# A change to a kernel

A Trainium2 kernel in raw Bass. Each change is traced through the code before it is run; then its result is given, and at the end why.

## The inputs

From the reference program:

~~~python
D_MODEL = 1024
BATCH = 1
SEQ = 1024
DEPTH = 1
DEC_BATCH = 8
DEC_SEQ = 4
PAST_LEN = 2048
PAGE_SIZE = 128
D_MIX = D_MODEL
D_RNN = D_MIX // 2
D_ATTN = D_MIX - D_RNN
N_RNN_BLOCKS = 8
RNN_BLOCK = D_RNN // N_RNN_BLOCKS
CONV_WIDTH = 4
LRU_C = 8.0
N_HEADS = 8
HEAD_DIM = D_ATTN // N_HEADS
DILATED_PATTERNS = ((128, 1), (512, 4), (2048, 16))
CLASS_BLOCK = 128
MAX_WINDOW = max(w for w, _ in DILATED_PATTERNS)
D_IN = 2 * D_RNN + 3 * D_ATTN
N_KEYS = 128
N_EXPERTS = N_KEYS * N_KEYS
PEER_HEADS = 8
PEER_QDIM = 256
PEER_HALF = PEER_QDIM // 2
PEER_TOPK = 16
PEER_TOKEN_BLOCK = 256
EPS = 1e-6
kernel_name = 'hymba_rglru_dilated_peer_step'
_drawn_inputs = setup_inputs
def setup_inputs(seed: int = 0) -> dict:
    key = jax.random.key(seed)
    ks = jax.random.split(key, 24)
    f32 = jnp.float32
    def nrm(k, shape, scale):
        return jax.random.normal(k, shape, f32) * scale
    win_buf = min(MAX_WINDOW, PAST_LEN)
    a0 = jax.random.uniform(ks[10], (DEPTH, D_RNN), f32, 0.9, 0.999)
    return {
        'x_prompt': nrm(ks[0], (BATCH, SEQ, D_MODEL), 1.0),
        'x_sample': nrm(ks[1], (DEC_BATCH, DEC_SEQ, D_MODEL), 1.0),
        'cache_k': nrm(ks[2], (DEPTH, DEC_BATCH, win_buf, N_HEADS, HEAD_DIM), 1.0),
        'cache_v': nrm(ks[3], (DEPTH, DEC_BATCH, win_buf, N_HEADS, HEAD_DIM), 1.0),
        'state_conv': nrm(ks[4], (DEPTH, DEC_BATCH, CONV_WIDTH - 1, D_RNN), 1.0),
        'state_h': nrm(ks[5], (DEPTH, DEC_BATCH, D_RNN), 0.5),
        'g_mix': 1.0 + nrm(ks[6], (DEPTH, D_MODEL), 0.05),
        'w_in': nrm(ks[7], (DEPTH, D_MODEL, D_IN), D_MODEL ** -0.5),
        'conv_w': nrm(ks[8], (DEPTH, CONV_WIDTH, D_RNN), CONV_WIDTH ** -0.5),
        'conv_b': nrm(ks[9], (DEPTH, D_RNN), 0.02),
        'w_a': nrm(ks[11], (DEPTH, N_RNN_BLOCKS, RNN_BLOCK, RNN_BLOCK), RNN_BLOCK ** -0.5),
        'b_a': nrm(ks[12], (DEPTH, D_RNN), 0.02),
        'w_x': nrm(ks[13], (DEPTH, N_RNN_BLOCKS, RNN_BLOCK, RNN_BLOCK), RNN_BLOCK ** -0.5),
        'b_x': nrm(ks[14], (DEPTH, D_RNN), 0.02),
        'lru_lambda': jnp.log(a0) - jnp.log1p(-a0),
        'g_rnn_out': 1.0 + nrm(ks[15], (DEPTH, D_RNN), 0.05),
        'g_attn_out': 1.0 + nrm(ks[16], (DEPTH, D_ATTN), 0.05),
        'w_out': nrm(ks[17], (DEPTH, D_MIX, D_MODEL), D_MIX ** -0.5),
        'g_ffn': 1.0 + nrm(ks[18], (DEPTH, D_MODEL), 0.05),
        'w_query': nrm(ks[19], (DEPTH, D_MODEL, PEER_HEADS * PEER_QDIM), D_MODEL ** -0.5),
        'sub_keys': nrm(ks[20], (DEPTH, PEER_HEADS, 2, N_KEYS, PEER_HALF), PEER_HALF ** -0.5),
        'expert_u': nrm(ks[21], (DEPTH, N_EXPERTS, D_MODEL), D_MODEL ** -0.5),
        'expert_v': nrm(ks[22], (DEPTH, N_EXPERTS, D_MODEL), PEER_HEADS ** -0.5),
        'g_final': 1.0 + nrm(ks[23], (D_MODEL,), 0.05),
    }
def setup_inputs(seed=0):
    import zlib
    import numpy as np
    out = dict(_drawn_inputs(seed))
    spreads = {}
    factors = {'b_a': 6.64, 'b_x': 6.214}
    for name, (base, spread) in spreads.items():
        noise = np.random.default_rng([zlib.crc32(name.encode()), seed]).standard_normal(out[name].shape)
        drawn = base * np.exp(spread * noise) if base else spread * noise
        out[name] = __import__('jax').numpy.asarray(drawn.astype(out[name].dtype))
    for name, factor in factors.items():
        out[name] = (out[name] * factor).astype(out[name].dtype)
    return out
~~~

## The kernel

This version passes the check below. Parts that the changes do not touch are left out, as marked.

~~~python
import math
from contextlib import ExitStack
from collections import namedtuple
from itertools import accumulate
import concourse.bass as bass
from concourse import mybir
F32, BF16, I32, U32 = mybir.dt.float32, mybir.dt.bfloat16, mybir.dt.int32, mybir.dt.uint32
ALU, ACT, AX = mybir.AluOpType, mybir.ActivationFunctionType, mybir.AxisListType
EPS = 1e-6
P = 128
HALF = 512
D = 1024
KC = D // P
DR = 512
CC = DR // P
SEQ, DB, DT = 1024, 8, 4
NS = DB * DT
NTOK = SEQ + NS
PT = SEQ // P
# ... lines 20 to 26 left out
R_CONVW, R_CONVB, R_BA, R_BX, R_LAM, R_GRNN, R_GATT, R_GMIX, R_GFFN, R_SCONV = 0, 4, 5, 6, 7, 8, 9, 10, 12, 14
R_SH = R_SCONV + DB * (CW - 1)
N_ROWS = R_SH + DB
class Shop:
    def __init__(self, nc, ctx, stage, last=True):
        self.nc, self.ctx, self.stage, self.sems, self.last = nc, ctx, stage, [], last
# ... lines 33 to 35 left out
        for n, (held, sem) in enumerate(self.sems):
# ... lines 37 to 39 left out
        for held, sem in self.sems:
# ... lines 41 to 45 left out
    def sem(self, name):
        held = self.nc.semaphore(f"{self.stage}_{name}")
        self.sems.append((held, held.__enter__()))
        return self.sems[-1][1]
def cols(tile, rows=P):
    return bass.ds(tile * P, rows)
class Constants:
    def __init__(self, nc, a, c, far, s, take, turned):
# ... lines 54 to 56 left out
        self.rows_landed, self.blocks_landed, self.gates_stored = (
            s.sem(x) for x in ("rows_landed", "blocks_landed", "gates_stored"))
# ... lines 59 to 65 stand in the diff
                (R_GMIX, a["g_mix"][0].rearrange("(r e) -> r e", e=DR)),
                (R_GFFN, a["g_ffn"][0].rearrange("(r e) -> r e", e=DR)),
# ... lines 68 to 73 stand in the diff
            for half in range(2):
                sp.dma_start(blocks[64 * half:64 * half + 64, g, :, 64 * half:64 * half + 64],
                             a[w][0].rearrange("(t two) i o -> two i t o", two=2)[half]).then_inc(self.blocks_landed, 16)
# ... lines 77 to 106 left out
    def act(self, act):
        act.wait_ge(self.params_ready, 1)
        act.wait_ge(self.step, 1)
        self.nc.scalar.activation(self.c.w2[:], self.c.w1[:], ACT.Exp, scale=-1.0).then_inc(self.exp_done, 1)
    def dve(self, dve):
        nc, c, n = self.nc, self.c, [0]
        def then(ins):
            n[0] += 1
            ins.then_inc(self.step, 1)
            dve.wait_ge(self.step, n[0])
        dve.wait_ge(self.turned_ready, 1)
        nc.vector.tensor_copy(c.par[:, :, 0:N_ROWS], self.turned[:, :, 0:N_ROWS]).then_inc(self.params_ready, 1)
        dve.wait_ge(self.params_ready, 1)
        lam = c.par[:, :, R_LAM]
        then(nc.vector.scalar_tensor_tensor(out=c.w1[:], in0=lam, scalar=-1.0, in1=lam, op0=ALU.mult, op1=ALU.max))
        for g, r in ((c.g_mix, R_GMIX), (c.g_ffn, R_GFFN)):
            then(nc.vector.tensor_copy(g[:].rearrange("p (r t) -> p r t", t=CC),
                                       c.par[:, :, r:r + 2].rearrange("p t r -> p r t")))
# ... lines 125 to 127 left out
    def take(self, name, shape, dt=F32):
        count = math.prod(shape[1:])
        words = count // 2 if dt is BF16 else count
        view = self.whole[0:shape[0], self.used:self.used + words]
        self.used += words
        assert self.used <= self.whole.shape[1], (name, self.used)
        if dt is not F32:
            view = view.bitcast(dt)
        if len(shape) == 3:
            view = view.rearrange("p (a n) -> p a n", a=shape[1])
        if len(shape) == 4:
            view = view.rearrange("p (a b n) -> p a b n", a=shape[1], b=shape[2])
        return view
Stage = namedtuple("Stage", "pool sp pe act dve")
class Doorway:
# ... lines 143 to 147 left out
    def leave(self, eng):
        eng.sem_inc(self.left, 1)
# ... lines 150 to 152 left out
    def act(self, eng, m):
        pass
    def dve(self, eng, m):
        pass
    def sp(self, eng, m):
        pass
# ... lines 159 to 161 left out
    def __init__(self, tok, first, last, cost, lead=0):
        self.tok, self.first, self.last = tok, first + lead, last
# ... lines 164 to 170 left out
    def act(self, eng, m):
        self.tok.act_to(eng, self.upto(m))
    def dve(self, eng, m):
        self.tok.dve_to(eng, self.upto(m))
    def sp(self, eng, m):
        self.tok.sp_to(eng, self.upto(m))
# ... lines 177 to 180 left out
        self.router, self.last = router, last
# ... lines 182 to 186 left out
    def act(self, eng, m):
        self.router.act_to(eng, self.upto(m))
    def dve(self, eng, m):
        if m < 0:
            self.router.dve_begin(eng)
        self.router.dve_to(eng, self.upto(m))
    def sp(self, eng, m):
        pass
    def pool(self, eng):
        self.router.pool_begin(eng)
class Ring:
    def __init__(self, s, banks):
        self.banks, self.size = banks, len(banks)
        self.made = s.sem("made")
        self.free = [s.sem(f"free{i}") for i in range(self.size)]
    def bank(self, n):
        return self.banks[n % self.size]
    def freed(self, n):
        return self.free[n % self.size]
    def room(self, eng, n):
        if n >= self.size:
            eng.wait_ge(self.freed(n), n // self.size)
    def filled(self, eng, n):
        eng.wait_ge(self.made, n + 1)
    def emptied(self, eng, n):
        eng.wait_ge(self.freed(n), n // self.size + 1)
# ... lines 213 to 218 left out
class Masks:
    def __init__(self, nc, c, far, s, take_held, take):
        self.nc, self.c, self.far = nc, c, far
        self.mult, self.bias = take_held("mult", [P, SEQ]), take_held("bias", [P, SEQ])
        self.s_mult, self.s_bias = take("s_mult", [NS, c.SK]), take("s_bias", [NS, c.SK])
        self.n_mult, self.n_bias = take("n_mult", [NS, DB, NS]), take("n_bias", [NS, DB, NS])
# ... lines 225 to 230 stand in the diff
        nc, c, dist = self.nc, self.c, self.dist
        nc.gpsimd.iota(self.jrow[:, 0:1], pattern=[[0, 1]], base=0, channel_multiplier=1).then_inc(self.iota_ready, 1)
        nc.gpsimd.iota(dist[:, 0:SEQ], pattern=[[-1, SEQ]], base=SEQ - P, channel_multiplier=1).then_inc(self.iota_ready, 1)
        pool.wait_ge(self.mask_done, 1)
        nc.gpsimd.iota(dist[0:NS, 0:HALF], pattern=[[-1, 4], [-4, P]], base=HALF,
                       channel_multiplier=0).then_inc(self.iota_ready, 1)
        nc.gpsimd.iota(dist[0:NS, HALF:c.SK], pattern=[[-1, 4], [-16, c.OLD]], base=PAST,
                       channel_multiplier=0).then_inc(self.iota_ready, 1)
# ... lines 239 to 246 stand in the diff
            ins.then_inc(self.step, 1)
            dve.wait_ge(self.step, n[0])
        def multiplicity(rows, width, out):
            di, bi, df, tm = (x[0:rows, 0:width] for x in (dist, bits, near, even))
            then(nc.vector.tensor_copy(df, di))
            then(nc.vector.tensor_scalar(out, df, 128.0, None, ALU.is_le))
            for dil, win in ((4, 512.0), (16, 2048.0)):
                then(nc.vector.tensor_single_scalar(bi, di, dil - 1, ALU.bitwise_and))
                then(nc.vector.tensor_copy(tm, bi))
                then(nc.vector.tensor_single_scalar(tm, tm, 0.0, ALU.is_equal))
                then(nc.vector.scalar_tensor_tensor(out=tm, in0=df, scalar=win, in1=tm, op0=ALU.is_le, op1=ALU.mult))
                then(nc.vector.tensor_tensor(out, out, tm, ALU.add))
# ... lines 259 to 268 stand in the diff
        for k, (width, out) in enumerate(((c.SK, self.s_mult), (DB * NS, new_mult))):
            dve.wait_ge(self.iota_ready, 4 + k)
            df = near[0:NS, 0:width]
            then(nc.vector.tensor_copy(df, dist[0:NS, 0:width]))
            then(nc.vector.tensor_scalar(df, df, self.jf[:, 0:1], None, ALU.add))
            then(nc.vector.tensor_copy(dist[0:NS, 0:width], df))
            multiplicity(NS, width, out)
            if k == 0:
                dve.sem_inc(self.mask_done, 1)
        then(nc.vector.tensor_scalar(even[0:NS, 0:DB * NS], df, self.jf[:, 0:1], None, ALU.is_le))
        then(nc.vector.tensor_tensor(new_mult, new_mult, even[0:NS, 0:DB * NS], ALU.mult))
        bias_of(self.s_bias, self.s_mult)
        bias_of(new_bias, new_mult)
        dve.sem_inc(self.kept, 1)
    def sp(self, sp):
        sp.wait_ge(self.mask_done, 1)
        for x, whole in enumerate((self.mult, self.bias)):
            sp.dma_start(self.far.mask[x], whole).then_inc(self.stored, 16)
        sp.wait_ge(self.kept, 1)
        for x, (some, new) in enumerate(((self.s_mult, self.n_mult), (self.s_bias, self.n_bias))):
            for b in range(DB):
                rows = slice(NS * (b % 4), NS * (b % 4) + NS)
                sp.dma_start(self.far.s_mask[x, b // 4, rows, 0:self.c.SK], some).then_inc(self.stored, 16)
                sp.dma_start(self.far.s_mask[x, b // 4, rows, self.c.SK:], new[:, b, :]).then_inc(self.stored, 16)
    def sp_end(self, sp):
        sp.wait_ge(self.stored, 16 * (2 + 4 * DB))
def project(nc, a, c, far, ctx, door, stage, tiles, take, banks, pace_of, first_things=None, masks=None, weights=None, here=None):
    NT = len(tiles)
    sample = tiles[-1] == PT
    first = tiles[0] == 0
    TP = (NT - 1) * P if sample else NT * P
    T = TP + (NS if sample else 0)
    base = tiles[0] * P
    size = lambda k: NS if tiles[k] == PT else P
# ... lines 303 to 306 left out
    at, cost = {}, []
    def place(key, weight):
        at[key] = len(at)
        cost.append(weight)
    for k in range(NT):
        for x in range(2):
            place(("N", k, x), 2)
# ... lines 314 to 323 left out
    if sample:
        place("L", 2)
# ... lines 326 to 347 stand in the diff
    xc_ready, a_done, gx_ready, root_done, gelu_done, c_done = (
        s.sem(x) for x in ("xc_ready", "a_done", "gx_ready", "root_done", "gelu_done", "c_done"))
    step, turned_in, q_ready, k_ready = s.sem("step"), s.sem("turned_in"), s.sem("q_ready"), s.sem("k_ready")
    y_stored, q_stored, k_stored = s.sem("y_stored"), s.sem("q_stored"), s.sem("k_stored")
    v_kept, k_kept = s.sem("v_kept"), s.sem("k_kept")
    v_out, k_out = ([s.sem(f"{x}_out{i}") for i in range(2)] for x in "vk")
    last_ready, last_out = s.sem("last_ready"), s.sem("last_out")
    span = lambda k: slice(k * P, k * P + size(k))
    over = slice(base, base + T)
    def pool_part(pool):
        pace.pool(pool)
        if first_things:
            first_things.pool(pool)
            first_things.pool_selectors(pool)
        if masks:
# ... lines 363 to 372 stand in the diff
                ring.filled(sp, at[kind, t, NCH - 1])
            sp.dma_start(w[:, o % 3, :], a["w_in_tiles"][o]).then_inc(w_landed[o % 3], 16)
        door.enter(sp)
# ... lines 376 to 382 stand in the diff
            first_things.sp_keep(sp)
        sp.dma_start(wgate, far.wgate).then_inc(wgate_landed, 16)
        pace.sp(sp, -1)
        n = 0
        for k in range(NT):
# ... lines 388 to 395 stand in the diff
                for ch in range(NCH):
# ... lines 397 to 402 left out
                if kind == "k" and t and not here:
# ... lines 404 to 408 left out
            if not here:
# ... lines 410 to 415 left out
        for k in range(NT):
# ... lines 417 to 428 left out
            sp.dma_start(dst, k_tok[0:rows, k % 2, :]).then_inc(k_out[k % 2], 16)
# ... lines 430 to 437 left out
        for sem in (k_stored,) if here else (y_stored, q_stored, k_stored):
# ... lines 439 to 442 left out
        if masks:
            masks.sp_end(sp)
    def pe_part(pe):
        if first_things:
            first_things.pe(pe)
        pace.pe(pe, -1)
        door.enter(pe)
        for k in range(NT):
            rows = size(k)
            for x in range(2):
                n = at["N", k, x]
# ... lines 454 to 460 stand in the diff
        pe.wait_ge(turned_in, 2 * NT)
        for t in range(CC):
            for o, kind in enumerate(KINDS):
                use = 4 * t + o
                pe.wait_ge(w_landed[use % 3], 16 * (use // 3 + 1))
                for ch, (lo, hi) in enumerate(CHUNKS):
                    n = at[kind, t, ch]
                    ring.room(pe, n)
                    for k in range(KC):
                        last = nc.tensor.matmul(ring.bank(n)[:, 0:hi - lo], w[:, use % 3, k * P:(k + 1) * P], xnT[:, k, lo:hi],
# ... lines 471 to 485 left out
        for k in range(NT):
# ... lines 487 to 495 left out
            for j in range(CC):
                last = nc.tensor.transpose(ring.bank(n)[0:rows, j * P:(j + 1) * P], kT[:, j, span(k)], c.ident[:])
            last.then_inc(ring.made, 1)
            pace.pe(pe, n)
        if sample:
# ... lines 501 to 503 left out
            for j in range(CC):
                last = nc.tensor.transpose(ring.bank(n)[0:36, j * P:(j + 1) * P], last_in[:, j, :], c.ident[:])
            last.then_inc(ring.made, 1)
            pace.pe(pe, n)
        ring.filled(pe, len(at) - 1)
# ... lines 509 to 529 stand in the diff
                pace.act(act, n)
                ring.filled(act, n)
                last = nc.scalar.activation(dst[:, lo:hi], ring.bank(n)[:, 0:hi - lo], ACT.Copy).then_inc(ring.freed(n), 1)
        def kept(kind, t):
            for ch in range(NCH):
                ring.emptied(act, at[kind, t, ch])
        def decay(t):
            for ch in range(NCH):
                ring.emptied(act, at["G", t, 0, ch])
            nc.scalar.activation(th, gr, ACT.Tanh, scale=c.coef[:, 1, t:t + 1]).then_inc(a_done, 1)
            act.wait_ge(a_done, 2 * t + 1)
            nc.scalar.activation(gr, gr, ACT.Exp, scale=c.coef[:, 0, t:t + 1]).then_inc(a_done, 1)
        def gelu(t):
            kept("g", t)
            nc.scalar.activation(gate[:, t % 2, :], gate[:, t % 2, :], ACT.Gelu_apprx_tanh).then_inc(gelu_done, 1)
# ... lines 545 to 552 stand in the diff
        for k in range(NT):
            if k + 1 < NT:
                square(k + 1)
# ... lines 556 to 561 stand in the diff
            keep(xr_of(t), "x", t)
            if t:
# ... lines 564 to 569 left out
            if t == 0:
                act.wait_ge(sq_done, NT)
            if t >= 2 and not here:
# ... lines 573 to 575 left out
            act.sem_inc(q_ready, 1)
            if t:
                root(t - 1)
            keep(kT[:, t, :], "k", t)
            kept("k", t)
            act.sem_inc(k_ready, 1)
            for g, (buf, row) in enumerate(((gr, R_BA), (gi, R_BX))):
                for ch, (lo, hi) in enumerate(CHUNKS):
# ... lines 584 to 588 left out
                    nc.scalar.activation(buf[:, lo:hi], ring.bank(n)[:, 0:hi - lo], ACT.Sigmoid,
                                         bias=c.par[:, t, row:row + 1]).then_inc(ring.freed(n), 1)
        decay(CC - 1)
        gelu(CC - 1)
        for k in range(NT):
            if k == 2:
                root(CC - 1)
            rows, n = size(k), at["V", k]
            pace.act(act, n)
            ring.filled(act, n)
            if k >= 2 and not here:
                act.wait_ge(v_out[k % 2], 16 * (k // 2))
            nc.scalar.activation(v_of(k), ring.bank(n)[0:rows, :], ACT.Copy).then_inc(ring.freed(n), 1)
            ring.emptied(act, n)
            act.sem_inc(v_kept, 1)
# ... lines 604 to 607 left out
    def dve_part(dve):
# ... lines 609 to 611 left out
            ins.then_inc(step, 1)
            dve.wait_ge(step, done[0])
# ... lines 614 to 623 stand in the diff
            nc.vector.tensor_tensor(xnT[:, 4 * x:4 * x + 4, span(k)],
                                    ring.bank(n).rearrange("p (j n) -> p j n", j=4)[:, :, 0:rows],
# ... lines 626 to 628 left out
            dve.sem_inc(turned_in, 1)
        wts = lambda t, j: c.par[:, t, R_CONVW + j:R_CONVW + j + 1]
        def conv(t):
# ... lines 632 to 634 left out
            then(nc.vector.tensor_scalar(xc[:, 0:TP], z[:, 0:TP], wts(t, CW - 1), c.par[:, t, R_CONVB:R_CONVB + 1],
                                         ALU.mult, ALU.add))
            for j in range(CW - 2, -1, -1):
                d = CW - 1 - j
                then(nc.vector.scalar_tensor_tensor(out=xc[:, d:TP], in0=z[:, 0:TP - d], scalar=wts(t, j),
                                                    in1=xc[:, d:TP], op0=ALU.mult, op1=ALU.add))
# ... lines 641 to 659 left out
            dve.sem_inc(xc_ready, 1)
# ... lines 661 to 670 left out
        def scan(t):
            dve.wait_ge(root_done, t + 1)
            then(nc.vector.tensor_tensor(gi, gi, th, ALU.mult))
            start = 0.0 if first else c.last[:, t:t + 1]
            then(nc.vector.tensor_tensor_scan(th[:, 0:TP], gr[:, 0:TP], gi[:, 0:TP], start, ALU.mult, ALU.add))
            if sample:
                v = lambda x: x[:, TP:T].rearrange("p (b w) -> p b w", b=DB)
                prev = c.par[:, t, R_SH:R_SH + DB]
                for j in range(DT):
                    then(nc.vector.tensor_tensor(v(th)[:, :, j], v(gr)[:, :, j], prev, ALU.mult))
                    then(nc.vector.tensor_tensor(v(th)[:, :, j], v(th)[:, :, j], v(gi)[:, :, j], ALU.add))
                    prev = v(th)[:, :, j]
                then(nc.vector.tensor_copy(last_in[:, t, 27:28], th[:, TP - 1:TP]))
                then(nc.vector.tensor_copy(last_in[:, t, 28:36], prev))
            else:
                then(nc.vector.tensor_copy(c.last[:, t:t + 1], th[:, TP - 1:TP]))
            dve.wait_ge(gelu_done, t + 1)
            then(nc.vector.tensor_tensor(xr_of(t), th, gate[:, t % 2, :], ALU.mult))
            dve.sem_inc(c_done, 1)
# ... lines 690 to 709 stand in the diff
                gated(t - 1)
            pass_over("g", t)
# ... lines 712 to 715 left out
            pass_over("k", t)
            if t:
# ... lines 718 to 723 stand in the diff
            rows, n = size(k), at["K", k]
            pace.dve(dve, at["V", k])
# ... lines 726 to 728 left out
            ring.filled(dve, n)
            if k >= 2:
                dve.wait_ge(k_out[k % 2], 16 * (k // 2))
            nc.vector.tensor_copy(k_tok[0:rows, k % 2, :], ring.bank(n)[0:rows, :]).then_inc(ring.freed(n), 1)
            ring.emptied(dve, n)
            dve.sem_inc(k_kept, 1)
        if sample:
            n = at["L"]
            pace.dve(dve, n)
            ring.filled(dve, n)
            nc.vector.tensor_copy(last_rows, ring.bank(n)[0:36, :]).then_inc(ring.freed(n), 1)
            ring.emptied(dve, n)
            dve.sem_inc(last_ready, 1)
        door.leave(dve)
    return Stage(pool_part, sp_part, pe_part, act_part, dve_part)
def coefficients(nc, c, dve, then):
    w1, w2, w3 = c.w1, c.w2, c.w3
    lam = c.par[:, :, R_LAM]
    then(nc.vector.tensor_scalar(w3[:], w2[:], 2.0, None, ALU.add))
    then(nc.vector.reciprocal(w1[:], w3[:]))
    then(nc.vector.tensor_tensor(w2[:], w2[:], w1[:], ALU.mult))
    then(nc.vector.tensor_tensor(w3[:], w2[:], w2[:], ALU.mult))
    then(nc.vector.tensor_scalar(w1[:], w3[:], 1.0 / 17, 1.0 / 15, ALU.mult, ALU.add))
    for k in (13, 11, 9, 7, 5, 3, 1):
        then(nc.vector.tensor_tensor(w1[:], w1[:], w3[:], ALU.mult))
        then(nc.vector.tensor_scalar(w1[:], w1[:], 1.0 / k, None, ALU.add))
    then(nc.vector.tensor_tensor(w1[:], w1[:], w2[:], ALU.mult))
    then(nc.vector.tensor_scalar(w3[:], lam, -1.0, 0.0, ALU.mult, ALU.max))
    then(nc.vector.scalar_tensor_tensor(out=w3[:], in0=w1[:], scalar=2.0, in1=w3[:], op0=ALU.mult, op1=ALU.add))
    then(nc.vector.tensor_scalar(c.coef[:, 0, :], w3[:], -LRU_C, None, ALU.mult))
    then(nc.vector.tensor_scalar(c.coef[:, 1, :], w3[:], LRU_C, None, ALU.mult))
def attend(nc, a, c, far, ctx, door, stage, tiles, yaT, take, banks, pace_of, here=None, masks=None, fetch=None, weights=None):
    PAIRS, NT, LAG_T, LAG_O = HEADS // 2, len(tiles), 2, 3
    KL, DUOS = (tiles[-1] + 1) * P, HEADS // 2 * len(tiles)
# ... lines 763 to 765 left out
    at = {}
# ... lines 767 to 779 left out
    ring = Ring(s, banks)
    if here:
        k_of, q_of = (lambda p: here.k[:, p, :]), (lambda p: here.q[:, p, :])
        v_of = lambda p, b, h: here.v[:, b, P * p + HD * h:P * p + HD * h + HD]
        mult, bias = masks.mult[:, SEQ - KL:SEQ], masks.bias[:, SEQ - KL:SEQ]
    else:
        kT, qT = take("kT", [P, 2, KL]), take("qT", [P, 2, NT * P])
        v = take("v_pair", [P, 2, KL // P, 2 * HD])
        mult, bias = take("mult_in", [P, KL]), take("bias_in", [P, KL])
# ... lines 789 to 792 left out
    stat = take("stat_a", [P, 4, 8])
# ... lines 794 to 798 left out
    top_ready, exp_done, den_ready, rden_ready, p_ready = (
        s.sem(x) for x in ("top_ready", "exp_done", "den_ready", "rden_ready", "p_ready"))
# ... lines 801 to 804 left out
    def sp_part(sp):
# ... lines 806 to 816 left out
        sp.dma_start(bias, far.mask[1, :, SEQ - KL:SEQ]).then_inc(masks_landed, 16)
        sp.dma_start(mult, far.mask[0, :, SEQ - KL:SEQ]).then_inc(masks_landed, 16)
# ... lines 819 to 893 left out
    def act_part(act):
        def exps(d, h):
# ... lines 896 to 898 left out
            nc.scalar.activation(held(d, h), logits[:, h, 0:length(d)], ACT.Exp, scale=SCALE,
                                 bias=of(d, h, 2)).then_inc(exp_done, 1)
        def norm(d, h):
            act.wait_ge(rden_ready, 2 * d + h + 1)
            nc.scalar.activation(held(d, h), held(d, h), ACT.Copy, scale=of(d, h, 4)).then_inc(p_ready, 1)
        def keep(d, h, x):
# ... lines 905 to 908 left out
            nc.scalar.activation(slot(d, h, x)[:, 0:hi - lo], ring.bank(n)[:, 0:hi - lo],
                                 ACT.Copy).then_inc(ring.freed(n), 1)
# ... lines 911 to 913 left out
        for k in range(DUOS + LAG_O):
# ... lines 915 to 929 left out
            if k >= LAG_O:
# ... lines 931 to 933 left out
                nc.scalar.activation(yaT[:, d // NT, d % NT * P:d % NT * P + P], ring.bank(at["O", d])[:, 0:P],
                                     ACT.Copy).then_inc(ring.freed(at["O", d]), 1)
        ring.emptied(act, at["O", DUOS - 1])
        door.leave(act)
    def dve_part(dve):
        def tops(d, h, x):
            n, (lo, hi) = at["S", d, h, x], chunks(d)[x]
            ring.filled(dve, n)
            if x == 0 and d:
                dve.wait_ge(exp_done, 2 * (d - 1) + h + 1)
# ... lines 944 to 946 left out
            nc.vector.tensor_tensor_reduce(out=logits[:, h, lo:hi], in0=ring.bank(n)[:, 0:hi - lo],
                                           in1=bias[:, edge + lo:edge + hi], scale=1.0,
                                           scalar=of(d, h, x - 1) if x else -3e38, op0=ALU.add,
                                           op1=ALU.max, accum_out=of(d, h, x)).then_inc(ring.freed(n), 1)
# ... lines 951 to 954 left out
        def weigh(d, h):
            dve.wait_ge(exp_done, 2 * d + h + 1)
            nc.vector.tensor_tensor_reduce(out=held(d, h), in0=held(d, h), in1=mult[:, KL - length(d):KL], scale=1.0,
                                           scalar=0.0, op0=ALU.mult, op1=ALU.add,
                                           accum_out=of(d, h, 3)).then_inc(den_ready, 1)
            dve.wait_ge(den_ready, 2 * d + h + 1)
            nc.vector.reciprocal(of(d, h, 4), of(d, h, 3)).then_inc(rden_ready, 1)
# ... lines 962 to 988 left out
def attend_sample(nc, a, c, far, ctx, door, yaT, col0, take, banks, pace_of):
    OLD, SK, NW = c.OLD, c.SK, c.SK + NS
    ROUNDS, G, CH, VR = DB // 4, 4, 9, 3
    at = {}
# ... lines 993 to 997 left out
    ring = Ring(s, banks)
# ... lines 999 to 1001 left out
    mult, bias = take("mult_s", [P, ROUNDS, NW]), take("bias_s", [P, ROUNDS, NW])
    logits, prob = take("logits_s", [P, NW]), take("prob_s", [P, NW])
    probT, o_tok, stat = take("probT_s", [P, CH, P]), take("o_tok", [P, DR]), take("stat_s", [P, 8])
# ... lines 1005 to 1008 left out
    zeroed, q_ready, top_ready, exp_done, den_ready, rden_ready = (
        s.sem(x) for x in ("zeroed", "q_ready", "top_ready", "exp_done", "den_ready", "rden_ready"))
# ... lines 1011 to 1016 left out
    def sp_part(sp):
# ... lines 1018 to 1022 left out
        def load_values(r, t):
# ... lines 1024 to 1026 left out
            src = a["cache_v_near"][r, t] if t < 4 else a["cache_v_old"][r, t - 4]
            sp.dma_start(vbuf[0:width(t), use % VR], src).then_inc(v_landed[use % VR], 16)
        door.enter(sp)
        sp.dma_start(qs, far.z[1].rearrange("j p n -> p j n")[:, :, SEQ:NTOK]).then_inc(small_landed, 16)
        sp.dma_start(ks, far.z[2].rearrange("j p n -> p j n")[:, :, SEQ:NTOK]).then_inc(small_landed, 16)
# ... lines 1032 to 1034 left out
        sp.dma_start(bias, far.s_mask[1].rearrange("r p n -> p r n")).then_inc(masks_landed, 16)
# ... lines 1036 to 1132 left out
    def act_part(act):
# ... lines 1134 to 1136 left out
        for r in range(ROUNDS):
# ... lines 1138 to 1143 left out
            nc.scalar.activation(prob, logits, ACT.Exp, scale=SCALE, bias=stat[:, 2:3]).then_inc(exp_done, 1)
            for x, (lo, hi) in enumerate(turns):
# ... lines 1146 to 1152 left out
                nc.scalar.activation(probT[0:rows, lo:hi, :].rearrange("p t n -> p (t n)"),
                                     ring.bank(n)[0:rows, 0:(hi - lo) * P], ACT.Copy).then_inc(ring.freed(n), 1)
# ... lines 1155 to 1162 left out
            nc.scalar.activation(o_tok, ring.bank(n), ACT.Copy, scale=stat[:, 4:5]).then_inc(ring.freed(n), 1)
            ring.emptied(act, n)
            act.sem_inc(o_ready, 1)
# ... lines 1166 to 1168 left out
    def dve_part(dve):
# ... lines 1170 to 1181 left out
        for r in range(ROUNDS):
# ... lines 1183 to 1187 left out
            if r:
                dve.wait_ge(exp_done, r)
            nc.vector.tensor_tensor_reduce(out=logits[:, 0:HALF], in0=ring.bank(new), in1=bias[:, r, 0:HALF], scale=1.0,
                                           scalar=-3e38, op0=ALU.add, op1=ALU.max,
                                           accum_out=stat[:, 0:1]).then_inc(ring.freed(new), 1)
            ring.filled(dve, old)
            ring.emptied(dve, new)
            nc.vector.tensor_tensor_reduce(out=logits[:, HALF:NW], in0=ring.bank(old)[:, 0:NW - HALF],
                                           in1=bias[:, r, HALF:NW], scale=1.0, scalar=stat[:, 0:1], op0=ALU.add,
                                           op1=ALU.max, accum_out=stat[:, 1:2]).then_inc(ring.freed(old), 1)
            ring.emptied(dve, old)
            nc.vector.tensor_scalar(stat[:, 2:3], stat[:, 1:2], -SCALE, None, ALU.mult).then_inc(top_ready, 1)
            dve.wait_ge(exp_done, r + 1)
            nc.vector.tensor_tensor_reduce(out=prob, in0=prob, in1=mult[:, r, :], scale=1.0, scalar=0.0, op0=ALU.mult,
                                           op1=ALU.add, accum_out=stat[:, 3:4]).then_inc(den_ready, 1)
# ... lines 1203 to 1205 left out
            nc.vector.reciprocal(stat[:, 4:5], stat[:, 3:4]).then_inc(rden_ready, 1)
# ... lines 1207 to 1213 left out
            for half in range(2):
                rows = slice(HD * half, HD * half + HD)
                for j in range(CC):
                    src = ring.bank(n)[rows, j * P:(j + 1) * P].rearrange("p (g h w) -> p g h w", g=G, w=DT)[:, :, 2 * j + half, :]
# ... lines 1218 to 1223 left out
class OutWeights:
# ... lines 1225 to 1229 left out
    def scale(self, pool, c):
# ... lines 1231 to 1234 left out
    def load_piece(self, sp, i):
        g, j = divmod(i, CC)
        if i == 0:
            sp.dma_start(self.g_row, self.a["g_ffn"].to_broadcast((P, D))).then_inc(self.landed[2], 16)
        lo = g * DR + j * P
        sp.dma_start((self.rnn, self.att)[g][:, j, :], self.a["w_out"][0, lo:lo + P, :]).then_inc(self.landed[g], 16)
def merge(nc, a, c, far, ctx, door, stage, tiles, yaT, take, banks, pace_of, here=None, weights=None, after_first=None):
    NT = len(tiles)
    LAG_R, LAG_N = 1, 2
    rows_of_tile = lambda k: NS if tiles[k] == PT else P
    at = {}
# ... lines 1246 to 1256 left out
    ring = Ring(s, banks)
    held = weights or OutWeights(s, a, take)
    w_rnn, w_att, g_row = held.rnn, held.att, held.g_row
    x_in, x2 = take("x_in2", [P, 2, D]), take("x2", [P, 2, D])
    xn, xf = take("xn2", [P, D]), take("xf", [P, 2, D])
    sq, xt = take("sq", [P, 2 * CC, P]), take("xt_out", [P, KC, P])
    yr = None if here else take("y_rnn", [P, 3, CC, P])
    stat, nothing = take("stat_m", [P, 2, 16]), take("nothing", [P, KC, P - NS]) if tiles[-1] == PT else None
    y_landed = [s.sem(f"y_landed{i}") for i in range(3)]
    x_landed, x2_stored = ([s.sem(f"{x}{i}") for i in range(2)] for x in ("x_landed", "x2_stored"))
    rnn_scaled, att_scaled = held.scaled
    sq_ready, ms_ready, rt_done, r_ready, x2_half, x2_ready = (
        s.sem(x) for x in ("sq_ready", "ms_ready", "rt_done", "r_ready", "x2_half", "x2_ready"))
    sqb_done, msb_ready, rtb_done, rb_ready, xn_ready = (
        s.sem(x) for x in ("sqb_done", "msb_ready", "rtb_done", "rb_ready", "xn_ready"))
    xf_ready, xt_ready, xt_stored, nothing_ready = (
        s.sem(x) for x in ("xf_ready", "xt_ready", "xt_stored", "nothing_ready"))
# ... lines 1274 to 1280 left out
    def sp_part(sp):
# ... lines 1282 to 1289 left out
        def load_x(k):
            if k >= 2:
                sp.wait_ge(x2_half, 2 * (k - 1))
            src = a["x_sample"].rearrange("b t d -> (b t) d") if tiles[k] == PT else a["x_prompt"][0, cols(tiles[k]), :]
            sp.dma_start(x_in[0:rows_of_tile(k), k % 2, :], src).then_inc(x_landed[k % 2], 16)
# ... lines 1295 to 1361 left out
            n, rows = at["T", k, x], rows_of_tile(k)
# ... lines 1363 to 1383 left out
    def act_part(act):
# ... lines 1385 to 1410 left out
        if not weights:
            act.wait_ge(held.landed[0], 16 * CC)
            for j in range(CC):
                nc.scalar.activation(w_rnn[:, j, :], w_rnn[:, j, :], ACT.Copy,
                                     scale=c.par[:, j, R_GRNN:R_GRNN + 1]).then_inc(rnn_scaled, 1)
# ... lines 1416 to 1430 left out
    def dve_part(dve):
# ... lines 1432 to 1440 left out
        def product(k, x):
            n, rows, (g, half) = at["R", k, x], rows_of_tile(k), divmod(x, 2)
            part = slice(half * HALF, (half + 1) * HALF)
# ... lines 1444 to 1471 left out
            n, rows = at["T", k, x], rows_of_tile(k)
# ... lines 1473 to 1506 left out
TB = 8
BAND = 32
GROUPS = 4
# ... lines 1510 to 1519 left out
FIND = 10
VSTEPS = 16
# ... lines 1522 to 1526 left out
class Tokens:
# ... lines 1528 to 1530 left out
        sb, sem = s.sb, s.sem
        self.idx, self.gate = sb("idx", [P, NTOK], I32), sb("gate_r", [P, NTOK])
        self.u_rows, self.v_rows = sb("u_rows", [P, U_SLOTS, D]), sb("v_rows", [P, V_SLOTS, D])
        self.xn, self.sums = sb("xn_tile", [P, D]), sb("sums", [P, D])
        self.resid, self.y_out, self.gfin = sb("resid", [P, D]), sb("y_out", [P, D]), sb("gfin", [P, D])
        self.dots, self.acts, self.share, self.stat = (
            sb("dots", [P, TB]), sb("acts", [P, TB]), sb("share_w", [P, TB]), sb("y_stat", [P, 4]))
# ... lines 1538 to 1546 left out
        self.sq_done, self.ms_done, self.rt_done, self.rinv_ready = (
            sem("sq_done"), sem("ms_done"), sem("rt_done"), sem("rinv_ready"))
        self.y_ready = sem("y_ready")
        self.steps = {"pool": 0, "sp": 0, "pe": 0, "act": 0, "dve": 0}
    def span(self, who, upto):
        upto = min(upto, STEPS)
        steps = range(self.steps[who], upto)
        self.steps[who] = max(upto, self.steps[who])
# ... lines 1555 to 1559 left out
    def pool_to(self, pool, upto):
        nc, a = self.nc, self.a
        for b, t in self.span("pool", upto):
# ... lines 1563 to 1571 left out
            if b >= 0 and t % GROUPS == GROUPS - 1:
                first = TB * b + t - GROUPS + 1
# ... lines 1574 to 1585 left out
        lo, rows = tile * P, NS if tile == PT else P
# ... lines 1587 to 1609 left out
        rows = NS if tile == PT else P
# ... lines 1611 to 1629 left out
    def combine(self, pe, b, t):
# ... lines 1631 to 1634 left out
        first = TB * b + t0
# ... lines 1636 to 1682 left out
        rows = slice(block * BAND, (block + 1) * BAND)
# ... lines 1684 to 1687 left out
    def square(self, act, tile):
        rows = NS if tile == PT else P
        act.wait_ge(self.added, tile + 1)
        self.nc.scalar.activation(self.sums[0:rows, :], self.y_out[0:rows, :], ACT.Square,
                                  accum_out=self.stat[0:rows, 0:1]).then_inc(self.sq_done, 1)
    def root(self, act, tile):
        rows = NS if tile == PT else P
        act.wait_ge(self.ms_done, tile + 1)
        self.nc.scalar.activation(self.stat[0:rows, 2:3], self.stat[0:rows, 1:2], ACT.Sqrt).then_inc(self.rt_done, 1)
# ... lines 1697 to 1702 left out
    def dve_to(self, dve, upto):
        nc = self.nc
        for b, t in self.span("dve", upto):
            ub = b + 1
            if ub < NB:
# ... lines 1708 to 1711 left out
                nc.vector.tensor_tensor_reduce(
                    out=self.u_rows[:, n % U_SLOTS, :], in0=self.u_rows[:, n % U_SLOTS, :], in1=self.xb[:, n // BAND % 2, :],
                    scale=1.0, scalar=0.0, op0=ALU.mult, op1=ALU.add, accum_out=self.dots[:, t:t + 1]).then_inc(self.dot_done, 1)
# ... lines 1715 to 1731 left out
        rows = NS if tile == PT else P
# ... lines 1733 to 1737 left out
        rows = NS if tile == PT else P
# ... lines 1739 to 1741 left out
    def scale(self, dve, tile):
        nc, rows = self.nc, NS if tile == PT else P
# ... lines 1744 to 1754 left out
class Router:
# ... lines 1756 to 1758 left out
        sem, H, K = s.sem, HEADS, TOPK
# ... lines 1760 to 1771 left out
        self.wide = banks[1][:, 0:2 * P].rearrange("p (c x n) -> p c x n", c=4, x=2)
# ... lines 1773 to 1778 left out
        self.exp_in, self.exp_done, self.chosen, self.turned = sem("exp_in"), sem("exp_done"), sem("chosen"), sem("turned")
        self.at = self.cand[:, 0, 0:4 * TOPK]
        self.rest = self.left.rearrange("p a n -> p (a n)").rearrange("p (a e) -> p a e", e=P)
        self.done = [0]
        self.steps = {"sp": 0, "pe": 0, "act": 0, "dve": 0}
# ... lines 1784 to 1796 left out
    def span(self, who, upto):
        steps = range(self.steps[who], upto)
        self.steps[who] = max(upto, self.steps[who])
# ... lines 1800 to 1863 left out
    def act_spread(self, act, r, g):
        act.wait_ge(self.turned, NG * r + g + 1)
        blocks = 1 if r == PT else 4
        for x, held in enumerate((self.tok.gate, self.tok.idx)):
            here = held[:, P * r:P * r + BAND * blocks].rearrange("p (c i) -> p c i", i=BAND)
            for k in range(4):
                rows = slice(BAND * k, BAND * (k + 1))
                src = self.wide[rows, 0:blocks, x, :].rearrange("p c (i k) -> p c i k", k=4)[:, :, :, k]
# ... lines 1872 to 1972 left out
    def dve_step(self, dve, r, i):
        if i < FIND or i >= FIND + NG * VSTEPS:
            return
        g, part = divmod(i - FIND, VSTEPS)
# ... lines 1977 to 2049 left out
def program(nc, a):
# ... lines 2051 to 2054 left out
    with ExitStack() as ctx:
# ... lines 2056 to 2058 left out
        c.par, c.coef = s.sb("par", [P, CC, N_ROWS]), s.sb("coef", [P, 2, CC])
        c.g_mix, c.g_ffn = s.sb("g_mix_T", [P, KC]), s.sb("g_ffn_T", [P, KC])
        c.tail, c.last = s.sb("tail", [P, CC, CW - 1]), s.sb("last", [P, CC])
# ... lines 2062 to 2065 left out
        with ExitStack() as held:
# ... lines 2067 to 2073 left out
            here = Resident(kept.take, early)
            masks = Masks(nc, c, far, s2, kept.take, top.take)
            first_things = Constants(nc, a, c, far, s2, kept.take, pair[1])
# ... lines 2077 to 2204 left out
        rows = _np.asarray(laid.pop(name))[0].reshape(DB, PAST, DR)
# ... lines 2206 to 2225 left out
~~~

## The check

Each version is built for the chip and then run in the instruction-level simulator with its race detector on. The run must end, and the outputs must be finite and agree with the reference within bounds. A version can fail by a data race, a semaphore race, a deadlock, NaN or inf, wrong values, a read of memory that it has not written, or a refusal by the build. The simulator fills memory that was never written with NaN and refuses most reads of bytes that still belong to an earlier tile.

## Change 1, to the kernel above

~~~diff
--- before.py
+++ after.py
@@ -59,7 +59,7 @@
         self.zeroed, self.pool_step, self.turned_ready, self.params_ready = (
             s.sem(x) for x in ("zeroed", "pool_step", "turned_ready", "params_ready"))
         self.exp_done, self.step, self.chosen = s.sem("exp_done"), s.sem("const_step"), s.sem("selectors")
-    def sp(self, sp):
+    def sp_rows(self, sp):
         a = self.a
         rows = [(R_CONVW, a["conv_w"][0]), (R_CONVB, a["conv_b"]), (R_BA, a["b_a"]), (R_BX, a["b_x"]),
                 (R_LAM, a["lru_lambda"]), (R_GRNN, a["g_rnn_out"]), (R_GATT, a["g_attn_out"]),
@@ -68,6 +68,8 @@
                 (R_SCONV, a["state_conv"][0].rearrange("b w e -> (b w) e")), (R_SH, a["state_h"][0])]
         for r, src in rows:
             sp.dma_start(self.table[r:r + src.shape[0], :], src).then_inc(self.rows_landed, 16)
+    def sp_gates(self, sp):
+        a = self.a
         sp.wait_ge(self.zeroed, 1)
         blocks = self.wgate.rearrange("p (g t) i -> p g t i", g=2)
         for g, w in enumerate(("w_a", "w_x")):
@@ -225,6 +227,7 @@
         self.dist, self.bits = take("dist", [P, SEQ], I32), take("bits", [P, SEQ], I32)
         self.near, self.even = take("near", [P, SEQ]), take("even", [P, SEQ])
         self.jrow, self.jf = take("jrow", [NS, 2], I32), take("jf", [NS, 1])
+        self.steps = [0]
         self.iota_ready, self.mask_done, self.step, self.kept, self.stored = (
             s.sem(x) for x in ("iota_ready", "mask_done", "mask_step", "masks_kept", "masks_stored"))
     def pool(self, pool):
@@ -239,8 +242,8 @@
         pool.wait_ge(self.mask_done, 2)
         nc.gpsimd.iota(dist[0:NS, 0:DB * NS].rearrange("p (b n) -> p b n", b=DB), pattern=[[4, DB], [-1, NS]], base=0,
                        channel_multiplier=0).then_inc(self.iota_ready, 1)
-    def dve(self, dve):
-        nc, c, n = self.nc, self.c, [0]
+    def dve(self, dve, part):
+        nc, c, n = self.nc, self.c, self.steps
         dist, bits, near, even = self.dist, self.bits, self.near, self.even
         def then(ins):
             n[0] += 1
@@ -259,10 +262,12 @@
             then(nc.vector.scalar_tensor_tensor(out=out, in0=df, scalar=0.0, in1=out, op0=ALU.is_ge, op1=ALU.mult))
         def bias_of(bias, mult):
             then(nc.vector.tensor_scalar(bias, mult, 0.0, NEG, ALU.is_equal, ALU.mult))
-        dve.wait_ge(self.iota_ready, 2)
-        multiplicity(P, SEQ, self.mult)
-        bias_of(self.bias, self.mult)
-        dve.sem_inc(self.mask_done, 1)
+        if part == 0:
+            dve.wait_ge(self.iota_ready, 2)
+            multiplicity(P, SEQ, self.mult)
+            bias_of(self.bias, self.mult)
+            dve.sem_inc(self.mask_done, 1)
+            return
         then(nc.vector.tensor_single_scalar(self.jrow[:, 1:2], self.jrow[:, 0:1], DT - 1, ALU.bitwise_and))
         then(nc.vector.tensor_copy(self.jf, self.jrow[:, 1:2]))
         new_mult, new_bias = (x.rearrange("p b n -> p (b n)") for x in (self.n_mult, self.n_bias))
@@ -326,22 +331,26 @@
     pace = pace_of(cost)
     s = Shop(nc, ctx, stage, last=False)
     ring = Ring(s, banks)
-    x_in, xn, stat = take("x_in", [P, 2, D]), take("xn", [P, D]), take("stat", [P, 2, 4])
+    deep = 4 if here else 2
+    x_in, xn, stat = take("x_in", [P, 2, D]), take("xn", [P, D]), take("stat", [P, deep, 4])
     xnT, w, wv = take("xnT", [P, KC, T]), take("w", [P, 3, KC * P]), take("wv", [P, KC, DR])
     wgate = take("wgate_in", [P, 2 * CC, P])
     gate = take("gate_z", [P, 2, T])
     xr, qz = (here.y, here.q) if here else (take("xr", [P, 2, T]), take("qz", [P, 2, T]))
     kT = here.k if here else take("kT_z", [P, CC, T])
-    xc, gr, gi, th = (take(x, [P, T]) for x in ("xc", "gr", "gi", "th"))
+    wide = take("xc_gr_gi_th", [P, 4 * T])
+    xc, gr, gi, th = (wide[:, x * T:(x + 1) * T] for x in range(4))
     k_tok = take("k_tok", [P, 2, DR])
     v_tok = here.v if here else take("v_tok", [P, 2, DR])
     xr_of = lambda t: xr[:, t if here else t % 2, :]
     qz_of = lambda t: qz[:, t if here else t % 2, :]
     v_of = lambda k: v_tok[0:size(k), k if here else k % 2, :]
+    x_of = lambda k: wide[:, (k - 2) * D:(k - 1) * D] if here and k >= 2 else x_in[0:size(k), k % 2, :]
+    xn_of = lambda k: k_tok.rearrange("p a n -> p (a n)") if here and k % 2 else xn[0:size(k), :]
     if sample:
         hist = take("hist", [P, DB, CW - 1 + DT])
         last_in, last_rows = take("last_in", [P, CC, 36]), take("last_rows", [36, DR])
-    x_landed, w_landed = [s.sem(f"x_landed{i}") for i in range(2)], [s.sem(f"w_landed{i}") for i in range(3)]
+    x_landed, w_landed = [s.sem(f"x_landed{i}") for i in range(deep)], [s.sem(f"w_landed{i}") for i in range(3)]
     wv_landed, wgate_landed = s.sem("wv_landed"), s.sem("wgate_landed")
     sq_done, ms_ready, rt_done, rinv_ready, xn_ready = (
         s.sem(x) for x in ("sq_done", "ms_ready", "rt_done", "rinv_ready", "xn_ready"))
@@ -363,10 +372,10 @@
             masks.pool(pool)
     def sp_part(sp):
         def load_x(k):
-            if k >= 2:
-                sp.wait_ge(xn_ready, k - 1)
+            if k >= deep:
+                sp.wait_ge(xn_ready, k - deep + 1)
             src = a["x_sample"].rearrange("b t d -> (b t) d") if tiles[k] == PT else a["x_prompt"][0, cols(tiles[k]), :]
-            sp.dma_start(x_in[0:size(k), k % 2, :], src).then_inc(x_landed[k % 2], 16)
+            sp.dma_start(x_of(k), src).then_inc(x_landed[k % deep], 16)
         def load_w(o):
             if o >= 3:
                 kind, t = KINDS[(o - 3) % 4], (o - 3) // 4
@@ -376,7 +385,11 @@
         load_x(0)
         load_x(1)
         if first_things:
-            first_things.sp(sp)
+            first_things.sp_rows(sp)
+        for k in range(2, deep):
+            load_x(k)
+        if first_things:
+            first_things.sp_gates(sp)
         for o in range(3):
             load_w(o)
         if first_things:
@@ -388,8 +401,8 @@
             for x in range(2):
                 pace.sp(sp, n)
                 n += 1
-            if k + 2 < NT:
-                load_x(k + 2)
+            if k + deep < NT:
+                load_x(k + deep)
         sp.dma_start(wv, a["w_v"]).then_inc(wv_landed, 16)
         for t in range(CC):
             for o, kind in enumerate(KINDS):
@@ -454,7 +467,7 @@
                 pe.wait_ge(xn_ready, k + 1)
                 ring.room(pe, n)
                 for j in range(4):
-                    last = nc.tensor.transpose(ring.bank(n)[:, j * P:j * P + rows], xn[0:rows, (4 * x + j) * P:(4 * x + j + 1) * P],
+                    last = nc.tensor.transpose(ring.bank(n)[:, j * P:j * P + rows], xn_of(k)[:, (4 * x + j) * P:(4 * x + j + 1) * P],
                                                c.ident[0:rows, 0:rows])
                 last.then_inc(ring.made, 1)
                 pace.pe(pe, n)
@@ -509,21 +522,21 @@
         door.leave(pe)
     def act_part(act):
         def square(k):
-            act.wait_ge(x_landed[k % 2], 16 * (k // 2 + 1))
+            act.wait_ge(x_landed[k % deep], 16 * (k // deep + 1))
             if k:
                 act.wait_ge(sq_done, k)
             junk = qz.rearrange("p a n -> p (a n)")[0:size(k), 0:D]
-            nc.scalar.activation(junk, x_in[0:size(k), k % 2, :], ACT.Square,
-                                 accum_out=stat[0:size(k), k % 2, 0:1]).then_inc(sq_done, 1)
+            nc.scalar.activation(junk, x_of(k), ACT.Square,
+                                 accum_out=stat[0:size(k), k % deep, 0:1]).then_inc(sq_done, 1)
         def norm(k):
             rows = size(k)
             act.wait_ge(ms_ready, k + 1)
-            nc.scalar.activation(stat[0:rows, k % 2, 2:3], stat[0:rows, k % 2, 1:2], ACT.Sqrt).then_inc(rt_done, 1)
+            nc.scalar.activation(stat[0:rows, k % deep, 2:3], stat[0:rows, k % deep, 1:2], ACT.Sqrt).then_inc(rt_done, 1)
             act.wait_ge(rinv_ready, k + 1)
-            if k:
-                ring.filled(act, at["N", k - 1, 1])
-            nc.scalar.activation(xn[0:rows, :], x_in[0:rows, k % 2, :], ACT.Copy,
-                                 scale=stat[0:rows, k % 2, 3:4]).then_inc(xn_ready, 1)
+            if k >= deep // 2:
+                ring.filled(act, at["N", k - deep // 2, 1])
+            nc.scalar.activation(xn_of(k), x_of(k), ACT.Copy,
+                                 scale=stat[0:rows, k % deep, 3:4]).then_inc(xn_ready, 1)
         def keep(dst, kind, t):
             for ch, (lo, hi) in enumerate(CHUNKS):
                 n = at[kind, t, ch]
@@ -545,8 +558,6 @@
         def root(t):
             act.wait_ge(gx_ready, t + 1)
             nc.scalar.activation(th, th, ACT.Sqrt).then_inc(root_done, 1)
-        if first_things:
-            first_things.act(act)
         pace.act(act, -1)
         door.enter(act)
         square(0)
@@ -556,6 +567,8 @@
             norm(k)
             for x in range(2):
                 pace.act(act, at["N", k, x])
+        if first_things:
+            first_things.act(act)
         for t in range(CC):
             if t >= 2 and not here:
                 act.wait_ge(y_stored, 16 * (t - 1))
@@ -614,10 +627,10 @@
         def root(k):
             rows = size(k)
             dve.wait_ge(sq_done, k + 1)
-            nc.vector.tensor_scalar(stat[0:rows, k % 2, 1:2], stat[0:rows, k % 2, 0:1], 1.0 / D, EPS,
+            nc.vector.tensor_scalar(stat[0:rows, k % deep, 1:2], stat[0:rows, k % deep, 0:1], 1.0 / D, EPS,
                                     ALU.mult, ALU.add).then_inc(ms_ready, 1)
             dve.wait_ge(rt_done, k + 1)
-            nc.vector.reciprocal(stat[0:rows, k % 2, 3:4], stat[0:rows, k % 2, 2:3]).then_inc(rinv_ready, 1)
+            nc.vector.reciprocal(stat[0:rows, k % deep, 3:4], stat[0:rows, k % deep, 2:3]).then_inc(rinv_ready, 1)
         def turned(k, x):
             rows, n = size(k), at["N", k, x]
             ring.filled(dve, n)
@@ -690,20 +703,19 @@
         def pass_over(kind, t):
             for ch in range(NCH):
                 pace.dve(dve, at[kind, t, ch])
-        if first_things:
-            first_things.dve(dve)
         pace.dve(dve, -1)
         door.enter(dve)
-        if first:
-            dve.wait_ge(first_things.exp_done, 1)
-            coefficients(nc, c, dve, then)
+        if here:
+            root(0)
+            first_things.dve(dve)
         for k in range(NT):
-            root(k)
+            if not here:
+                root(k)
+            elif k + 1 < NT:
+                root(k + 1)
             for x in range(2):
                 pace.dve(dve, at["N", k, x])
                 turned(k, x)
-        if masks:
-            masks.dve(dve)
         for t in range(CC):
             pass_over("x", t)
             if t:
@@ -718,6 +730,11 @@
                 scan(t - 1)
             for x in range(2 * NCH):
                 pace.dve(dve, at["G", t, x // NCH, x % NCH])
+            if first and t == 0:
+                dve.wait_ge(first_things.exp_done, 1)
+                coefficients(nc, c, dve, then)
+            if masks and t < 2:
+                masks.dve(dve, t)
         gated(CC - 1)
         spread(CC - 1)
         for k in range(NT):
~~~

### Trace

1. Hunks in order.
 - `Constants.sp` splits into `sp_rows` (rows to `table`, `rows_landed`) and `sp_gates` (waits `zeroed`, fills `blocks`).
 - `Masks` gains `self.steps = [0]`; `dve(dve, part)` counts `mask_step` through it, with part 0 returning after `mask_done` 1.
 - `project`: `deep = 4 if here else 2`; `stat` becomes `[P, deep, 4]`; `xc, gr, gi, th` become slices of `wide`; `x_of`, `xn_of` are new; `x_landed` has `deep` semaphores.
 - SP: `load_x` waits `xn_ready` at `k - deep + 1`; loads 2 and 3 go between rows and gates; later loads are `k + deep`.
 - PE: the transposes read `xn_of(k)`.
 - ACT: `square` and `norm` use `deep`; `norm` waits on `at["N", k - deep // 2, 1]`; `first_things.act` moves after the norm loop.
 - DVE: `root` runs one tile ahead; `first_things.dve` moves after `root(0)`; `coefficients` and the masks move into the `t` loop.

2. Shapes of `x_of`. With `here`, P is 128, D is 1024. If NT is 4 and there is no sample, T is 512, so `wide` is [128, 2048] and `x_of(2)` is columns 0:1024, `x_of(3)` 1024:2048. These cover `xc, gr` and `gi, th`. What if NT exceeds 4? `x_of(4)` would need columns 2048:3072, which exist only if T is at least 768. NT for the `here` stage is set in lines left out. `merge` and `masks.mult[:, SEQ - KL:SEQ]` allow any. If NT is 4 the `load_x(k + deep)` branch never fires. For NT above 4, the wait for k = 4 is `xn_ready >= 1`, though `x_of(4)` is a fresh address, so no reuse arises. The size of `xr`, `kT` in `here` is not printed either.

3. Can `wide` as a 2-D tile be sliced? `wide[:, x * T:(x + 1) * T]` is [P, T], the former shape. The total of floats is the same, 4T. `stat` grows by 8 words, 32 bytes; three or four semaphores' worth of change is two more. Small.

4. `xn_of(k)` for odd k is `k_tok`, [P, 2, 512] viewed as [P, 1024]: the right width. `k_tok.rearrange("p a n -> p (a n)")` merges adjacent dims. It has all 128 rows; `norm` writes `xn_of(k)` from `x_of(k)`, both 128 rows when the tile is full. Before the first read, `norm(1)` writes `k_tok`. `k_tok` is later written by DVE in the "K" loop after `ring.filled(dve, at["K", k])`; PE's K transposes come after its N transposes in program order, and MATMULs complete in order by the Trainium skill's tensor engine page, so the reads are over.

5. Reuse of `xn`. `norm(2)` writes `xn` after `ring.filled(act, at["N", 0, 1])`, i.e. `made >= at + 1`; PE raises `made` in order on the last transpose. `norm(3)` waits for `at["N", 1, 1]`, the last reader of `k_tok`. `norm(1)` waits on nothing for `k_tok`: no earlier accessor in this stage (the stage is the first, `first_things` present). For `deep` 2, `deep // 2` is 1, giving the old `if k` rule. PE waits `xn_ready >= k + 1`, incremented by ACT in order. ACT cycle: `norm(2)` waits PE on tile 0, PE waits `xn_ready` 1 and `ring.room`, which DVE `turned` frees. Closed below if DVE reaches `turned(0)`.

6. ACT walk: `square(0)`, then k=0: `square(1)`, `norm(0)`; k=1: `square(2)`, `norm(1)`. `square(2)` waits `x_landed[2] >= 16`, `16 * (2 // 4 + 1)`. It writes `accum_out` to `stat[:, 2, 0:1]`, a slot of its own. Each semaphore receives exactly one DMA for k under 4, so no shared fill. `junk` writes `qz` in order behind `sq_done`.

7. DVE walk: `root(0)` waits `sq_done` 1, then `rt_done` 1, which ACT gives in `norm(0)` after `ms_ready` 1; ACT before that does `square(1)`, needing only x tile 1. No wait on DVE other than `ms_ready`. Then `first_things.dve(dve)`: waits `turned_ready`, from PE's `first_things.pe`, first in `pe_part`; that needs `rows_landed` (SP before gates) and pool's identity. It then raises `params_ready` 1, and steps. Does it wait `exp_done`? Earlier, `coefficients` waited `exp_done` separately, outside it. The printed `act` waits `step >= 1`, met by the first `then`; nothing printed in `dve` waits ACT. Then k=0: `root(1)` waits `sq_done` 2, `rt_done` 2. ACT is at `norm(1)` after `square(2)`, which needs x tile 2.

8. Does x tile 2 arrive? SP: `load_x(0)`, `load_x(1)`, `sp_rows`, `load_x(2)`, `load_x(3)`, no wait since k < deep. Then `sp_gates` waits `zeroed`, raised elsewhere (left out). So DVE `root(1)` ends, `turned(0, x)` follows. `turned` uses `c.g_mix`, written by `first_things.dve` before. At k=1: `root(2)` waits `sq_done` 3 and `rt_done` 3. ACT `norm(2)` does Sqrt before the `ring.filled` wait: `ms_ready` 3 then `rt_done`, `rinv_ready` 3, then `ring.filled` on N,0,1. PE has tile 0 filled if `ring.room` holds: DVE has done `turned(0, *)` before `root(2)`. But ACT at k=1 first did `square(2)`, `norm(1)`; and at k=2 does `square(3)`, `norm(2)`. Good. k=2: `root(3)` needs `sq_done` 4 and `rt_done` 4; ACT `norm(2)` finishes `xn` after PE tile 0; then k=3, `norm(3)` Sqrt, then `ring.filled` N,1,1, which needs PE tile 1. No cycle.

9. `first_things.act` after the norm loop: waits `params_ready` 1 and `step` 1, both long done; raises `exp_done`. It writes `c.w2` from `c.w1`; DVE's `coefficients` first overwrites `w1` after `exp_done`. `coefficients` runs at t=0 after the "G" pace. The first reader of `coef` is `decay`, ACT; where is the wait? In act, `decay(0)` is called in the t=1 pass (564 to 569 left out) or at the end. Before its first `coef` read `decay` prints only `ring.emptied` on G. What orders ACT's `coef` read after `coefficients`? Formerly the same read was ordered by DVE's `xnT` increments. Now the DVE writes sit after t=0's "xc_ready" (conv happens before).

10. Follow that. `decay(0)` on ACT reads `c.coef[:, 1, 0:1]`. Before it in the t=1 pass stands `keep(xr_of(1), "x", 1)`, waiting `ring.filled` on X,1. PE fills those after G,0, needing `ring.room`, freed by DVE's `turned`, which comes before `coefficients`. G on PE needs `xc_ready` 1, raised in `conv(0)`, which precedes `coefficients`. Does anything in 564 to 569 wait DVE? That is not printed; at t=1 those lines hold `if t:` with decay and gelu probably. The DVE increments after `coefficients` are `mask_done`, `gx_ready`, `c_done`; of these `mask_done` and `gx_ready` likely belong elsewhere: `gx_ready` follows `gated(t - 1)`, which reads `th` after `a_done`, so comes after `decay`. So no increment between `coefficients(0)` and `decay(0)` is visible on the ACT path, unless `step` is waited in an omitted line.

11. Is timing relevant? The race detector judges order, not luck. DVE also has `then`, which waits on itself through `step`; ACT never waits `step` of `project` in printed lines. The diff shows no new `act.wait_ge` for `coef`. The hunk context of `decay` (printed in full) has no such wait, and none of the changed ACT lines adds one.

12. Remaining: `wide` reuse. `x_of(2)` spans `xc, gr`; `conv(0)` writes `xc` after DVE has passed `turned(3)`, i.e. after `xn_ready` 4, through PE's `made`. ACT's `gr, gi` writes follow its own norms, with `ring.filled` on later entries between. Masks: part 0 at t=0, part 1 at t=1; `self.steps` carries the `mask_step` count, so its waits stay exact. SP's `masks.sp_end` waits `mask_done` later; pool waits `mask_done` 1 after its iotas; no cycle shows. Part 1 reuses `dist` after `iota_ready` 4.

13. Ranking: the unordered pair is DVE's last write of `c.coef` in `coefficients` against ACT's `scale=c.coef[:, 1, t:t + 1]` in `decay(0)`. It is met at the second channel group. If DVE is late the read finds unwritten bytes, but mask work follows `coefficients`, so DVE probably gets there first and the detector reports the missing order. An omitted wait in lines 564 to 569 would close it. Forecast: a data race.

Verdict before the run: it fails with a data race (chance of passing: 42 in 100).

### Result

The version failed with a data race.

~~~text
RaceCondition: Single-core race (core 0)
READ(coef) without proper synchronization with prior op WRITE(coef) which is DVE instruction #49, but this READ is only synchronized with DVE instructions through #25.
Prior Instruction I-1797 : DVE TensorScalarPtr wait:S[project_early_step]>=28 out=[dt.float32@coef_set+4:[[8, 128], [1, 4]]] in=[dt.float32@w3_set:[[4, 128], [1, 4]], 8] op0=AluOpType.mult reverse0=False op1=AluOpType.bypass reverse1=False apply_transpose=False is_tensor_scalar_addr=False is_scalar_tensor_tensor=False is_tensor_tensor_scan=False negate_second_output=False  update:S[project_early_step]++1
Current Instruction I-1214 : ACT Activation wait:S[project_early_free4]>=2 out=[dt.float32@arena_set+24339:[[26400, 128], [1, 512]]] in=[dt.float32@arena_set+23315:[[26400, 128], [1, 512]], 0, dt.float32@coef_set+4:[[8, 128], [1, 1]], 0] func=ActivationFunctionType.Tanh  update:S[project_early_a_done]++1
~~~

## Trying a fix

Steps 9, 10 and 13 name it: DVE #49, step wait 28, writes `c.coef[:, 1, :]`; ACT I-1214, the Tanh of `decay(0)`, is ordered only through DVE #25. The moved `coefficients` call needs a DVE signal that `decay` awaits before both `coef` reads; `params_ready` can carry it.

~~~diff
--- before.py
+++ after.py
@@ -550,4 +550,6 @@
             for ch in range(NCH):
                 ring.emptied(act, at["G", t, 0, ch])
+            if first and t == 0:
+                act.wait_ge(first_things.params_ready, 2)
             nc.scalar.activation(th, gr, ACT.Tanh, scale=c.coef[:, 1, t:t + 1]).then_inc(a_done, 1)
             act.wait_ge(a_done, 2 * t + 1)
@@ -734,4 +736,5 @@
                 dve.wait_ge(first_things.exp_done, 1)
                 coefficients(nc, c, dve, then)
+                dve.sem_inc(first_things.params_ready, 1)
             if masks and t < 2:
                 masks.dve(dve, t)
~~~

The last `then` waits for the final `coef` write before DVE raises `params_ready` to 2, so Tanh and Exp both follow it. DVE needs only ACT's earlier `exp_done` there, so no cycle shows. The second increment follows the first, so waits for 1 stay safe, and no semaphore or space is added. The main risk is a later race hidden by this one, likely around the masks' storage in left-out lines. Chance of passing: 77 in 100.

The patched version passed the check.

The run confirms that the added order closes the reported race and that no later fault shows; the patched version was not run on a chip. The patch cures the fault: one wait before `decay(0)` covers the Tanh and the Exp, and later passes follow in ACT's order. It gives up only starting `decay(0)` before `coefficients` ends; part 0 of the masks stays outside the wait. The forecast's masks risk was a guess at left-out lines, and no such race appeared.

## Why change 1 failed

The deciding rule is in the Trainium skill's architecture page: engines run in parallel and are ordered only by semaphores. Before the change, program order on DVE put the `coef` writes ahead of the `turned` evacuations and the `turned_in` increments, whose effects reach ACT through PE and the ring.

On a chip. The result could be wrong: if ACT arrives first it reads `c.coef` before DVE has written it. Whether it would is timing, not run.

The trace in hindsight. The forecast was right. Steps 9 and 10 decided it, by asking what orders ACT's `coef` read after the moved writes. Step 10 rested on the left-out lines at the head of the `t` loop; the message settles that no wait there closes it.

Step 5's "no earlier accessor in this stage" agrees with the printed lines. Whether those bytes had an earlier user outside the stage cannot be read, as the lines of `program` that set up the arenas are left out, but the patched version passed with the same unguarded `norm(1)`. A guess in step 10: "`gx_ready` follows `gated(t - 1)`, which reads `th`". `gated` is not printed, and the guess is false: it is `spread(t - 1)` that waits for `a_done`, reads `th` and raises `gx_ready`. False in step 10: its list of the DVE increments after `coefficients`, "`mask_done`, `gx_ready`, `c_done`", is not complete. The printed lines also raise `kept` in part 1 of the masks, and `k_kept` and `ring.freed` in the "K" loop. The message shows that none of them orders the read. Misplaced in step 11: `decay` is not hunk context; it is printed in the kernel between two hunks, without such a wait. Garbled in step 3: "three or four semaphores' worth of change is two more" does not parse; `x_landed` goes from 2 to 4, two more. False in step 12: "SP's `masks.sp_end` waits `mask_done` later". The printed `sp_end` waits on `self.stored`; it is `Masks.sp` that waits on `mask_done` and then on `kept`. The verdict did not rest on this.

NT for this stage stays unprinted; the message's 512-column operands fit T = 512.

To carry over. When a block that writes a shared table is moved later on its engine, list every reader on other engines and find for each a chain of increments and waits that starts when the moved write is complete and ends before the read; a wait on the reader's own increments orders nothing against the writer.
